# A change to a kernel

A Trainium2 kernel in raw Bass. Each change is traced through the code before it is run; then its result is given, and at the end why.

## The inputs

From the reference program:

~~~python
D_MODEL = 1024
BATCH = 1
SEQ = 256
DEPTH = 1
DEC_BATCH = 1
DEC_SEQ = 1024
PAST_LEN = 256
GRID_W = 64
D_ATT = 512
N_HEADS_ATT = 8
HEAD_DIM = 64
WIN_H = 8
WIN_W = 16
BAND_W = 2 * WIN_W
ATT_QBLOCK = 128
ATT_SCALE = HEAD_DIM ** -0.5
NEG_INF = -1e30
D_RG = 512
N_RG_BLOCKS = 8
RG_BLOCK = D_RG // N_RG_BLOCKS
CONV_W = 4
CONV_PAD_L = 2
CONV_PAD_R = 1
RG_C = 8.0
D_IN = 3 * D_ATT + 2 * D_RG
D_MIX = D_ATT + D_RG
N_KEYS = 128
N_EXPERTS = N_KEYS * N_KEYS
PEER_HEADS = 8
PEER_D_KEY = 256
PEER_D_HALF = PEER_D_KEY // 2
PEER_TOPK = 16
PEER_CHUNK = 128
RMS_EPS = 1e-6
kernel_name = "hybrid_natten_rglru_peer_diffusion_step"
_drawn_inputs = setup_inputs
def setup_inputs(seed: int = 0) -> dict:
    key = jax.random.key(seed)
    ks = jax.random.split(key, 26)
    nrm = lambda k, shape, s: jax.random.normal(k, shape, jnp.float32) * s
    lam_u = jax.random.uniform(ks[18], (DEPTH, 2, D_RG), jnp.float32, minval=0.9, maxval=0.999)
    return {
        "x_prompt": nrm(ks[0], (BATCH, SEQ, D_MODEL), 1.0),
        "x_sample": nrm(ks[1], (DEC_BATCH, DEC_SEQ, D_MODEL), 1.0),
        "c": nrm(ks[2], (DEC_BATCH, D_MODEL), 1.0),
        "cache_k": nrm(ks[3], (DEC_BATCH, DEPTH, PAST_LEN, N_HEADS_ATT, HEAD_DIM), 1.0),
        "cache_v": nrm(ks[4], (DEC_BATCH, DEPTH, PAST_LEN, N_HEADS_ATT, HEAD_DIM), 1.0),
        "state_rglru": nrm(ks[5], (DEC_BATCH, DEPTH, 2, D_RG), 0.5),
        "c_ctx": nrm(ks[6], (D_MODEL,), 1.0),
        "w_mod": nrm(ks[7], (DEPTH, D_MODEL, 6 * D_MODEL), 0.5 * D_MODEL ** -0.5),
        "b_mod": nrm(ks[8], (DEPTH, 6 * D_MODEL), 0.02),
        "norm_mix_w": 1.0 + nrm(ks[9], (DEPTH, D_MODEL), 0.02),
        "w_in": nrm(ks[10], (DEPTH, D_MODEL, D_IN), D_MODEL ** -0.5),
        "rpb": nrm(ks[11], (DEPTH, N_HEADS_ATT, 2 * WIN_H - 1, 2 * WIN_W - 1), 0.1),
        "conv_w": nrm(ks[12], (DEPTH, CONV_W, D_RG), CONV_W ** -0.5),
        "conv_b": nrm(ks[13], (DEPTH, D_RG), 0.02),
        "rg_w_a": nrm(ks[14], (DEPTH, 2, N_RG_BLOCKS, RG_BLOCK, RG_BLOCK), RG_BLOCK ** -0.5),
        "rg_b_a": nrm(ks[15], (DEPTH, 2, D_RG), 0.02),
        "rg_w_i": nrm(ks[16], (DEPTH, 2, N_RG_BLOCKS, RG_BLOCK, RG_BLOCK), RG_BLOCK ** -0.5),
        "rg_b_i": nrm(ks[17], (DEPTH, 2, D_RG), 0.02),
        "rg_lambda": jnp.log(lam_u) - jnp.log1p(-lam_u),
        "w_out": nrm(ks[19], (DEPTH, D_MIX, D_MODEL), D_MIX ** -0.5),
        "norm_ffn_w": 1.0 + nrm(ks[20], (DEPTH, D_MODEL), 0.02),
        "peer_w_q": nrm(ks[21], (DEPTH, D_MODEL, PEER_HEADS * PEER_D_KEY), D_MODEL ** -0.5),
        "peer_sub_keys": nrm(ks[22], (DEPTH, 2, N_KEYS, PEER_D_HALF), PEER_D_HALF ** -0.5),
        "peer_u": nrm(ks[23], (DEPTH, N_EXPERTS, D_MODEL), D_MODEL ** -0.5),
        "peer_v": nrm(ks[24], (DEPTH, N_EXPERTS, D_MODEL), 0.5),
        "norm_f_w": 1.0 + nrm(ks[25], (D_MODEL,), 0.02),
    }
def setup_inputs(seed=0):
    import zlib
    import numpy as np
    out = dict(_drawn_inputs(seed))
    spreads = {}
    factors = {'cache_k': 3.426,
     'cache_v': 2.861,
     'state_rglru': 6.07,
     'norm_mix_w': 2.859,
     'rpb': 8.0,
     'rg_b_a': 8.0,
     'rg_b_i': 6.837,
     'norm_ffn_w': 4.646,
     'norm_f_w': 2.803}
    for name, (base, spread) in spreads.items():
        noise = np.random.default_rng([zlib.crc32(name.encode()), seed]).standard_normal(out[name].shape)
        drawn = base * np.exp(spread * noise) if base else spread * noise
        out[name] = __import__('jax').numpy.asarray(drawn.astype(out[name].dtype))
    for name, factor in factors.items():
        out[name] = (out[name] * factor).astype(out[name].dtype)
    return out
~~~

## The kernel

This version passes the check below. Parts that the changes do not touch are left out, as marked.

~~~python
from contextlib import ExitStack
import numpy as np
import concourse.bass as bass
from concourse import mybir
FP32 = mybir.dt.float32
FP32R = mybir.dt.float32r
U32 = mybir.dt.uint32
I32 = mybir.dt.int32
ALU = mybir.AluOpType
ACT = mybir.ActivationFunctionType
AX = mybir.AxisListType.X
P = 128
D = 1024
KD = D // P
LATENT, CONTEXT = 1024, 256
T = LATENT + CONTEXT
TILES = T // P
LATENT_TILES = LATENT // P
DENSE_TILES, GATHER_TILES = 6, 4
CHUNKS = ((0, 512), (512, 512), (1024, 256))
SLAB = 512
HEADS, HD = 8, 64
GRID_W, WIN_H, WIN_W = 64, 8, 16
ROW_OFFSETS = 2 * WIN_H
# ... lines 25 to 28 left out
RG_TILES = 4
N_KEYS = 128
PEER_HEADS = 8
TOPK = 16
# ... lines 33 to 35 left out
class Chain:
    def __init__(self, engine, semaphore):
        self.engine, self.semaphore, self.n = engine, semaphore, 0
    def step(self, instruction):
        instruction.then_inc(self.semaphore, 1)
        self.n += 1
    def wait(self):
        self.engine.wait_ge(self.semaphore, self.n)
    def link(self, instruction):
        self.step(instruction)
        self.wait()
    def reset(self):
        self.engine.sem_clear(self.semaphore)
        self.n = 0
class Scope:
    def __init__(self, nc, stage):
        self.nc, self.stage, self.stack, self.semaphores = nc, stage, ExitStack(), []
    def __enter__(self):
        return self
    def __exit__(self, *error):
        return self.stack.__exit__(*error)
    def sb(self, name, shape, dtype=FP32):
        return self.stack.enter_context(self.nc.sbuf_tensor(f"{self.stage}_{name}", shape, dtype))
    def psum(self, name, shape):
        return self.stack.enter_context(self.nc.psum_tensor(f"{self.stage}_{name}", shape, FP32))
    def sem(self, name):
        semaphore = self.stack.enter_context(self.nc.semaphore(f"{self.stage}_{name}"))
        self.semaphores.append(semaphore)
        return semaphore
    def block(self, clear=False):
        if clear:
            self.stack.callback(self.clear_semaphores)
        return self.stack.enter_context(self.nc.Block())
    def clear_semaphores(self):
        for semaphore in self.semaphores:
            self.nc.sync.sem_clear(semaphore)
def constants_and_modulation(nc, io, keep, scratch):
    RING = 3
# ... lines 74 to 81 left out
        slab = s.sb("slab", [P, RING, KD, SLAB])
        gate = s.sb("gate", [P, 2, 2, D])
        col_ps = [s.psum(f"col_ps{n}", [P, SLAB]) for n in range(2)]
        gate_ps = [s.psum(f"gate_ps{n}", [P, SLAB]) for n in range(4)]
        small_in = s.sem("small_in")
        slab_in = [s.sem(f"slab_in{n}") for n in range(RING)]
# ... lines 88 to 94 left out
        own = s.sem("own_vector")
        own_pool = s.sem("own_pool")
        gate_out = s.sem("gate_out")
        block = s.block(clear=True)
# ... lines 99 to 115 left out
        def _(pool):
            c = Chain(pool, own_pool)
            c.link(nc.gpsimd.memset(keep["ident"][:, :], 0.0))
            c.link(nc.gpsimd.affine_select(out=keep["ident"][:, :], in_=keep["ident"][:, :],
                                           compare_op=ALU.not_equal, fill=1.0, base=0,
                                           pattern=[[-1, P]], channel_multiplier=1))
            c.link(nc.gpsimd.iota(keep["iota_int"][:, :], pattern=[[1, P]], base=0, channel_multiplier=0))
            c.link(nc.gpsimd.tensor_copy(keep["iota"][:, :], keep["iota_int"][:, :]))
        @block.scalar
        def _(act):
            act.wait_ge(small_in, 80)
            nc.scalar.activation(silu[:, :, :], cond[:, :, :], ACT.Silu).then_inc(silu_ready, 1)
# ... lines 128 to 179 left out
def input_norm(nc, io, keep, hT):
    with Scope(nc, "norm") as s:
# ... lines 182 to 187 left out
        ps = [s.psum(f"ps{n}", [P, KD, P]) for n in range(2)]
# ... lines 189 to 196 left out
        own = s.sem("own_vector")
        block = s.block()
# ... lines 199 to 203 left out
        def _(sp):
            def load(i, _):
                for j in range(2):
                    sp.wait_ge(xn_ready, 2 * i)
                    sp.dma_start(x[:, j, :], io["x"][2 * i + j]).then_inc(x_in[j], 16)
            pairs(sp, load)
        @block.scalar
        def _(act):
            act.wait_ge(eps_ready, 1)
            def body(i, _):
                c = Chain(act, own_act)
                for j in range(2):
                    act.wait_ge(x_in[j], 16 * i + 16)
                    c.link(nc.scalar.activation(square[:, j, :], x[:, j, :], ACT.Square, accum_out=total[:, j:j + 1]))
                    nc.scalar.activation(total[:, j:j + 1], total[:, j:j + 1], ACT.Sqrt, scale=1.0 / D,
                                         bias=eps[:, 0:1]).then_inc(root_ready, 1)
# ... lines 220 to 228 left out
        def _(pe):
            def body(i, _):
                for j in range(2):
                    pe.wait_ge(xn_ready, 2 * i + j + 1)
                    pe.wait_ge(placed, 2 * i)
                    for k in range(KD):
                        last = nc.tensor.transpose(ps[j][:, k, :], xn[:, j, k * P:(k + 1) * P], keep["ident"][:, :])
                    last.then_inc(turned, 1)
            pairs(pe, body)
        @block.vector
        def _(dve):
            nc.vector.memset(eps[:, :], EPS).then_inc(eps_ready, 1)
            def body(i, cnd):
                for j in range(2):
                    dve.wait_ge(root_ready, 2 * i + j + 1)
                    nc.vector.reciprocal(rstd[:, j:j + 1], total[:, j:j + 1]).then_inc(rstd_ready, 1)
                for j in range(2):
                    dve.wait_ge(turned, 2 * i + j + 1)
                    for k in range(KD):
                        last = nc.vector.tensor_scalar(
                            hT[:, k, bass.ts(2 * i + j, P)], ps[j][:, k, :], keep["factor"][:, 0, k, cnd:cnd + 1],
# ... lines 250 to 356 stand in the diff
        decays_ready = s.sem("decays_ready")
        ratio_ready = s.sem("ratio_ready")
        root_ready = s.sem("root_ready")
# ... lines 360 to 483 stand in the diff
        q_own = s.sb("q_own", [P, HEADS, P])
        score = s.sb("score", [P, 2, SPAN + PAST])
        prob = s.sb("prob", [P, 2, SPAN + PAST])
        probT = s.sb("probT", [P, 2, 7, P])
        low = s.sb("low", [P, HEADS])
        total = s.sb("total", [P, HEADS])
        share = s.sb("share", [P, HEADS])
# ... lines 491 to 511 left out
        own = s.sem("own_vector")
        block = s.block()
# ... lines 514 to 526 left out
        def _(sp):
            sp.dma_start(k_ctx[:, :, :], io["k_ctxT"]).then_inc(ctx_in, 16)
            sp.dma_start(v_ctx[:, :, :], io["v_ctx"].rearrange("l p n -> p l n")).then_inc(ctx_in, 16)
            sp.wait_ge(bias_ready, 1)
            for half in range(2):
                sp.dma_start(bias[half * 64:half * 64 + 64, :, half:half + 15, :], io["rel_bias"]).then_inc(bias_in, 16)
        @block.gpsimd
        def _(pool):
# ... lines 535 to 538 left out
            pool.sem_inc(bias_ready, 1)
            nc.gpsimd.memset(q_own[:, :, :], 0.0).then_inc(zeroed, 1)
            pool.wait_ge(bias_in, 32)
            rows = HEADS * ROW_OFFSETS
# ... lines 543 to 549 left out
            pool.sem_inc(bias_ready, 1)
            pool.wait_ge(s_taken, 4 * HEADS)
# ... lines 552 to 554 left out
            pool.sem_inc(bias_ready, 1)
        @block.tensor
        def _(pe):
            pe.wait_ge(ctx_in, 32)
            def body(n, b, key0, _, width, __):
                pe.wait_ge(q_ready, n + 1)
                keys = parts(width)
                def scores(h):
                    pe.wait_ge(s_taken, 8 * n + h - 1) if h >= 2 else pe.wait_ge(s_taken, 8 * n)
# ... lines 564 to 571 stand in the diff
                    pe.wait_ge(prob_ready, 8 * n + h + 1)
                    pe.wait_ge(probT_ready, 8 * n + h)
                    for i, (at, w) in enumerate(keys):
                        last = nc.tensor.transpose(t_ps[0:w, i * P:(i + 1) * P], prob[:, h % 2, at:at + w],
                                                   keep["ident"][:, :])
# ... lines 577 to 607 left out
        def _(act):
            def body(n, b, key0, _, width, __):
                full = width + PAST
                keys = parts(width)
                def exp(h):
# ... lines 613 to 615 left out
                    nc.scalar.activation(prob[:, h % 2, 0:full], score[:, h % 2, 0:full], ACT.Exp,
                                         bias=low[:, h:h + 1], accum_out=total[:, h:h + 1]).then_inc(prob_ready, 1)
# ... lines 618 to 636 left out
                nc.scalar.activation(catT[:, 0:4, bass.ds(b * P, P)], a_ps[:, :].rearrange("p (j q) -> p j q", q=P),
                                     ACT.Copy).then_inc(att_placed, 1)
            tiles(act, body)
        @block.vector
        def _(dve):
            dve.wait_ge(zeroed, 1)
            def body(n, b, key0, offset, width, generation):
                c = Chain(dve, own)
# ... lines 645 to 651 stand in the diff
                if width:
                    dve.wait_ge(bias_ready, 1 + generation)
                for h in range(HEADS):
                    dve.wait_ge(s_made, 8 * n + h + 1)
                    dve.wait_ge(prob_ready, 8 * n + h - 1) if h >= 2 else dve.wait_ge(prob_ready, 8 * n)
                    if width:
                        c.step(nc.vector.tensor_tensor(
# ... lines 659 to 663 left out
                    dve.sem_inc(s_taken, 1)
# ... lines 665 to 670 left out
                nc.vector.tensor_tensor(att[:, :].rearrange("p (h d) -> p h d", h=HEADS),
                                        o_ps[:, :].rearrange("p (h d) -> p h d", h=HEADS),
                                        share[:, :].unsqueeze(2).broadcast_to([P, HEADS, HD]),
                                        ALU.mult).then_inc(att_ready, 1)
# ... lines 675 to 678 left out
def out_projection(nc, io, keep, catT, scratch):
    with Scope(nc, "out") as s:
# ... lines 681 to 693 left out
        w_in = s.sem("w_in")
# ... lines 695 to 707 left out
        own = s.sem("own_vector")
        block = s.block()
# ... lines 710 to 751 left out
                        last = nc.tensor.transpose(t_ps[j][:, k, :], xn[:, j, k * P:(k + 1) * P], keep["ident"][:, :])
# ... lines 753 to 758 left out
            def copy(i):
                for j in range(2):
                    act.wait_ge(projected, 2 * i)
                    nc.scalar.activation(cat[:, j, :, :], catT[:, :, bass.ds((2 * i + j) * P, P)], ACT.Copy)\
                      .then_inc(cat_ready, 1)
# ... lines 764 to 806 left out
    SLABS = PEER_HEADS // 2
# ... lines 808 to 810 left out
        slab = s.sb("slab", [P, 2, KD, SLAB])
# ... lines 812 to 832 left out
        slab_in = [s.sem(f"slab_in{n}") for n in range(2)]
        slab_done = [s.sem(f"slab_done{n}") for n in range(2)]
# ... lines 835 to 845 left out
        e_ready = s.sem("e_ready")
# ... lines 847 to 851 left out
        own = s.sem("own_vector")
        block = s.block()
# ... lines 854 to 1071 left out
def place_weights(nc, io, keep, scratch, first, second, weight, tiles):
    BATCH, BATCHES = 4, 4
    STEP = BATCH * BATCHES
    with Scope(nc, "place") as s:
        mine = s.sb("mine", [P, 3, P])
        cols = s.sb("cols", [P, 3, P])
# ... lines 1078 to 1080 left out
        ps = [s.psum(f"ps{n}", [P, SLAB]) for n in range(BATCHES)]
# ... lines 1082 to 1085 left out
        made = s.sem("made")
        placed = s.sem("placed")
        stored = [s.sem(f"stored{n}") for n in range(2)]
        own = s.sem("own_vector")
        block = s.block()
# ... lines 1091 to 1126 left out
        def _(pool):
            def body(t, j, m, before):
                for b in range(BATCHES):
                    at = m * STEP + b * BATCH
                    pool.wait_ge(hot_ready, BATCHES * before + b + 1)
                    nc.gpsimd.tensor_tensor(
                        hot[:, b, 0, :, :], hot[:, b, 0, :, :],
                        cols[:, 2, bass.ds(at, BATCH)].unsqueeze(2).broadcast_to([P, BATCH, N_KEYS]),
                        ALU.mult).then_inc(left_ready, 1)
            walk(pool, None, body)
# ... lines 1137 to 1141 left out
                    last = nc.tensor.transpose(turn_ps[:, n * P:(n + 1) * P], mine[:, n, :], keep["ident"][:, :])
# ... lines 1143 to 1153 left out
        def _(act):
            def start(t, j, i):
                act.wait_ge(stored[j], 16 * i)
            def body(t, j, m, before):
                for b in range(BATCHES):
                    act.wait_ge(made, BATCHES * before + b + 1 + BATCHES)
                    nc.scalar.activation(grid[j][:, :, bass.ds(m * STEP + b * BATCH, BATCH)],
                                         ps[b][:, :].rearrange("p (t n) -> p n t", t=BATCH), ACT.Copy)\
                      .then_inc(placed, 1)
            walk(act, start, body)
        @block.sync
        def _(sp):
            g = scratch["g"].rearrange("b a t -> a b t")
            with sp.Fori(0, tiles // 2) as i:
                for j in range(2):
                    sp.wait_ge(placed, (2 * i + j + 1) * per_tile + BATCHES)
                    sp.dma_start(g[:, :, bass.ds((2 * i + j) * P, P)], grid[j][:, :, :]).then_inc(stored[j], 16)
            for j in range(2):
                sp.wait_ge(stored[j], 16 * (tiles // 2))
def experts(nc, io, scratch, expert_id, share):
    ROUNDS, PAIR = N_KEYS // 2, 2
    TOK = DENSE_TILES * P
    HALF = TOK // 2
    BATCH, RING = 8, 4
    PER_TILE = SLOTS // BATCH
    with Scope(nc, "exp") as s:
        xT = [s.sb(f"xT_{n}", [P, KD, TOK], FP32R) for n in ("hi", "lo")]
        u = [s.sb(f"u_{n}", [P, 2, KD, P], FP32R) for n in ("hi", "lo")]
        v = [s.sb(f"v_{n}", [P, 2, PAIR, D], FP32R) for n in ("hi", "lo")]
        w = [s.sb(f"w_{n}", [P, 2, PAIR, TOK], FP32R) for n in ("hi", "lo")]
        acc = s.sb("acc", [P, DENSE_TILES, D])
# ... lines 1185 to 1195 left out
        gelu = s.sb("gelu", [P, 2, BATCH])
# ... lines 1197 to 1223 left out
        gelu_ready = s.sem("gelu_ready")
# ... lines 1225 to 1228 left out
        block = s.block()
# ... lines 1230 to 1403 left out
        def _(dve):
# ... lines 1405 to 1417 left out
            def body(r, parity, tile):
# ... lines 1419 to 1466 left out
                D, X = dot_product, add_row
# ... lines 1468 to 1482 left out
def final_norm(nc, io, scratch):
    with Scope(nc, "last") as s:
# ... lines 1485 to 1493 left out
        w_in = s.sem("w_in")
# ... lines 1495 to 1501 left out
        own = s.sem("own_vector")
        block = s.block()
# ... lines 1504 to 1508 left out
        def _(sp):
            sp.dma_start(norm_w[:, :], io["norm_f"].partition_broadcast(P)).then_inc(w_in, 16)
            sp.dma_start(gate[:, :, :], scratch["gate"][1]).then_inc(w_in, 16)
# ... lines 1512 to 1521 left out
            for j in range(2):
                sp.wait_ge(y_out[j], 16 * TILES // 2)
        @block.scalar
        def _(act):
            act.wait_ge(x2_ready, 1)
            def body(i, _):
                c = Chain(act, own_act)
                for j in range(2):
                    act.wait_ge(x2_ready, 2 * i + j + 2)
                    c.link(nc.scalar.activation(square[:, :], f[:, j, :], ACT.Square, accum_out=total[:, j:j + 1]))
                    nc.scalar.activation(total[:, j:j + 1], total[:, j:j + 1], ACT.Sqrt, scale=1.0 / D,
                                         bias=eps[:, 0:1]).then_inc(root_ready, 1)
                c.reset()
            pairs(act, body)
        @block.vector
        def _(dve):
            nc.vector.memset(eps[:, :], EPS).then_inc(x2_ready, 1)
            dve.wait_ge(w_in, 32)
            def body(i, cnd):
                c = Chain(dve, own)
                for j in range(2):
# ... lines 1543 to 1545 left out
                    nc.vector.tensor_tensor(f[:, j, :], f[:, j, :], x1[:, j, :], ALU.add).then_inc(x2_ready, 1)
                for j in range(2):
# ... lines 1548 to 1550 left out
                    nc.vector.scalar_tensor_tensor(y[:, j, :], f[:, j, :], rstd[:, j:j + 1], norm_w[:, :],
                                                   ALU.mult, ALU.mult).then_inc(y_ready, 1)
                c.reset()
            pairs(dve, body)
def program(nc, io, stop=99):
    scratch = {name: nc.dram_tensor(f"scratch_{name}", shape, FP32).ap() for name, shape in SCRATCH.items()}
    with Scope(nc, "keep") as s:
        keep = {
            "ident": s.sb("ident", [P, P]),
# ... lines 1560 to 1563 left out
        }
        constants_and_modulation(nc, io, keep, scratch)
        if stop <= 1: return
# ... lines 1567 to 1579 stand in the diff
            out_projection(nc, io, keep, catT, scratch)
            if stop <= 6: return
        with Scope(nc, "peer") as r:
            expert_id = r.sb("expert_id", [P, GATHER_TILES * SLOTS], I32)
            share = r.sb("share", [P, GATHER_TILES * SLOTS])
            with Scope(nc, "routes") as q:
                first = q.sb("first", [P, TILES * PEER_HEADS // 2, 2 * TOPK])
# ... lines 1587 to 1599 left out
    arrays, io = laid_out(inputs), {}
    for name, a in arrays.items():
        io[name] = nc.dram_tensor(f"in_{name}", a.shape, mybir.dt.from_np(a.dtype), kind="ExternalInput").ap()
    for name, shape in OUTPUTS.items():
        io[name] = nc.dram_tensor(f"out_{name}", shape, FP32, kind="ExternalOutput").ap()
# ... lines 1605 to 1611 left out
def laid_out(inputs):
    a = {k: np.asarray(x) for k, x in inputs.items()}
    def columns(rows):
        rows = np.atleast_2d(rows)
        return np.ascontiguousarray(rows.reshape(rows.shape[0], -1, P).transpose(2, 0, 1))
    w_in = a["w_in"][0].reshape(D, 5, 512)
    blocks = np.zeros((RG_TILES, P, 4, P), np.float32)
    for n, w in enumerate((a["rg_w_a"][0, 0], a["rg_w_i"][0, 0], a["rg_w_a"][0, 1], a["rg_w_i"][0, 1])):
        for b in range(8):
            at = 64 * (b % 2)
# ... lines 1622 to 1625 left out
    toeplitz = rpb[:, :, k_col - q_col + GRID_W - 1]
    out = {
        "x": np.concatenate([a["x_sample"][0], a["x_prompt"][0]]).reshape(TILES, P, D),
        "cond": np.ascontiguousarray(columns(np.stack([a["c"][0], a["c_ctx"]])).transpose(0, 2, 1)),
        "w_mod": a["w_mod"][0],
        "b_mod": a["b_mod"][0],
# ... lines 1632 to 1638 stand in the diff
        "rg_blocks": blocks,
        "rg_cols": columns(np.concatenate([a["conv_w"][0], a["conv_b"], a["rg_b_a"][0], a["rg_b_i"][0],
                                           a["rg_lambda"][0], a["state_rglru"][0, 0]])),
        "w_out": a["w_out"][0],
        "w_q": a["peer_w_q"][0],
        "keysT": np.ascontiguousarray(a["peer_sub_keys"][0].transpose(2, 0, 1)),
# ... lines 1645 to 1650 left out
~~~

## The check

Each version is built for the chip and then run in the instruction-level simulator with its race detector on. The run must end, and the outputs must be finite and agree with the reference within bounds. A version can fail by a data race, a semaphore race, a deadlock, NaN or inf, wrong values, a read of memory that it has not written, or a refusal by the build. The simulator fills memory that was never written with NaN and refuses most reads of bytes that still belong to an earlier tile.

## Change 1, to the kernel above

~~~diff
--- before.py
+++ after.py
@@ -250,107 +250,45 @@
                             keep["mod_cols"][:, 0, k, cnd:cnd + 1], ALU.mult, ALU.add)
                     last.then_inc(placed, 1)
             pairs(dve, body)
-def input_projection(nc, io, hT, fused, v):
+RG = dict(conv=0, conv_bias=4, bias_a=5, bias_i=7, lam=9, state=11, decay=13, decay_neg=15)
+RG_ROWS, RG_ALL = 13, 17
+X0, Y0, Q0, K0 = 1, 5, 9, 13
+def projection_and_rg_lru(nc, io, keep, hT, fused, v):
     w_in = io["w_in"].rearrange("(j p) n -> p j n", p=P)
+    segments = ((0, LATENT), (LATENT, CONTEXT))
+    HALF = SLAB // 2
+    SLABS, SLOTS_PER_SLAB = 4, 8
+    PRODUCTS = 4 * len(CHUNKS)
+    V_UNITS = 2 * TILES
     with Scope(nc, "proj") as s:
-        slab = s.sb("slab", [P, 2, KD, SLAB])
+        slab = [s.sb(f"slab{n}", [P, KD, HALF]) for n in range(2)]
         k_out = s.sb("k_out", [P, 2, SLAB])
-        ps = [s.psum(f"ps{n}", [P, SLAB]) for n in range(6)]
-        slab_in = [s.sem(f"slab_in{n}") for n in range(2)]
-        slab_done = [s.sem(f"slab_done{n}") for n in range(2)]
-        made = s.sem("made")
-        taken = [s.sem("taken_act"), s.sem("taken_dve")]
-        v_made = s.sem("v_made")
-        v_taken = s.sem("v_taken")
-        stored = s.sem("stored")
-        block = s.block()
-        VK = TILES + 2
-        @block.sync
-        def _(sp):
-            with sp.Fori(0, 2) as a:
-                for n in range(2):
-                    sp.wait_ge(slab_done[n], a)
-                    sp.dma_start(slab[:, n, :, :], w_in[:, :, bass.ts(2 * a + n, SLAB)]).then_inc(slab_in[n], 16)
-            for n in range(2):
-                sp.wait_ge(slab_done[n], 2)
-                at = (4, 1)[n] * SLAB
-                sp.dma_start(slab[:, n, :, :], w_in[:, :, at:at + SLAB]).then_inc(slab_in[n], 16)
-            sp.wait_ge(v_taken, VK)
-            for t in range(2):
-                sp.dma_start(io["new_v"][t * P:(t + 1) * P, :], v[:, LATENT_TILES + t, :]).then_inc(stored, 16)
-                sp.dma_start(io["new_k"][t * P:(t + 1) * P, :], k_out[:, t, :]).then_inc(stored, 16)
-            sp.wait_ge(stored, 64)
-        @block.tensor
-        def _(pe):
-            with pe.Fori(0, 2) as a:
-                for n in range(2):
-                    pe.wait_ge(slab_in[n], 16 * a + 16)
-                    for ct in range(4):
-                        turn = 4 * n + ct
-                        pe.wait_ge(taken[turn % 2], 4 * a + turn // 2)
-                        for k in range(KD):
-                            for c, (at, width) in enumerate(CHUNKS):
-                                last = nc.tensor.matmul(ps[3 * (turn % 2) + c][:, 0:width],
-                                                        slab[:, n, k, ct * P:(ct + 1) * P],
-                                                        hT[:, k, at:at + width], start=(k == 0), stop=(k == KD - 1))
-                        last.then_inc(made, 1)
-                    pe.wait_ge(made, 8 * a + 4 * n + 4)
-                    pe.sem_inc(slab_done[n], 1)
-            pe.wait_ge(taken[0], 8)
-            pe.wait_ge(taken[1], 8)
-            for i in range(VK):
-                t = i if i < TILES else i - 2
-                if i == 0 or i == TILES:
-                    pe.wait_ge(slab_in[i // TILES], 48)
-                if i >= 4:
-                    pe.wait_ge(v_taken, i - 3)
-                for k in range(KD):
-                    last = nc.tensor.matmul(ps[i % 4][:, :], hT[:, k, t * P:(t + 1) * P], slab[:, i // TILES, k, :],
-                                            start=(k == 0), stop=(k == KD - 1))
-                last.then_inc(v_made, 1)
-        @block.scalar
-        def _(act):
-            with act.Fori(0, 2) as a:
-                for turn in range(0, 8, 2):
-                    act.wait_ge(made, 8 * a + turn + 1)
-                    for c, (at, width) in enumerate(CHUNKS):
-                        last = nc.scalar.activation(fused[:, 8 * a + turn, at:at + width], ps[c][:, 0:width], ACT.Copy)
-                    last.then_inc(taken[0], 1)
-        @block.vector
-        def _(dve):
-            with dve.Fori(0, 2) as a:
-                for turn in range(1, 8, 2):
-                    dve.wait_ge(made, 8 * a + turn + 1)
-                    for c, (at, width) in enumerate(CHUNKS):
-                        last = nc.vector.tensor_copy(fused[:, 8 * a + turn, at:at + width], ps[3 + c][:, 0:width])
-                    last.then_inc(taken[1], 1)
-            for i in range(VK):
-                dve.wait_ge(v_made, i + 1)
-                out = v[:, i, :] if i < TILES else k_out[:, i - TILES, :]
-                nc.vector.tensor_copy(out, ps[i % 4][:, :]).then_inc(v_taken, 1)
-RG_COLUMNS = dict(conv=0, conv_bias=4, bias_a=5, bias_i=7, decay=9, state=11)
-def rg_lru(nc, io, fused, catT):
-    segments = ((0, LATENT), (LATENT, CONTEXT))
-    with Scope(nc, "rg") as s:
-        cols = s.sb("cols", [P, 13, RG_TILES])
-        now = s.sb("now", [P, 13])
-        decay = s.sb("decay", [P, 2])
-        decay_neg = s.sb("decay_neg", [P, 2])
-        work = s.sb("work", [P, 4, 2])
+        cols = s.sb("cols", [P, RG_ALL, RG_TILES])
+        taps = s.sb("taps", [P, 5])
+        now = s.sb("now", [P, RG_ALL])
+        work = s.sb("work", [P, 4, 2, RG_TILES])
         weights = s.sb("weights", [P, 4, P])
         states = s.sb("states", [P, 2, RG_TILES])
-        xc = s.sb("xc", [P, T])
         r = s.sb("r", [P, T])
         i_gate = s.sb("i_gate", [P, T])
         a_t = s.sb("a_t", [P, T])
         q_t = s.sb("q_t", [P, T])
         h = [s.sb("h_fwd", [P, T]), s.sb("h_bwd", [P, T])]
-        gelu = s.sb("gelu", [P, T])
-        ps = [s.psum(f"ps{n}", [P, 3 * SLAB]) for n in range(2)]
+        ps = [s.psum(f"ps{n}", [P, SLAB]) for n in range(6)]
+        gate_ps = [s.psum(f"gate_ps{n}", [P, SLAB]) for n in range(2)]
+        slab_in = [s.sem(f"slab_in{n}") for n in range(2)]
+        made = s.sem("made")
+        taken = s.sem("taken")
+        v_made = s.sem("v_made")
+        v_taken = s.sem("v_taken")
+        k_turned = s.sem("k_turned")
+        k_taken = s.sem("k_taken")
+        stored = s.sem("stored")
         cols_in = s.sem("cols_in")
         weights_in = s.sem("weights_in")
         e_ready = s.sem("e_ready")
         decay_asked = s.sem("decay_asked")
+        now_ready = s.sem("now_ready")
         conv_ready = s.sem("conv_ready")
         product = s.sem("product")
         gates_ready = s.sem("gates_ready")
@@ -360,124 +298,239 @@
         scanned = s.sem("scanned")
         gelu_ready = s.sem("gelu_ready")
         tile_done = s.sem("tile_done")
-        stored = s.sem("stored")
         own_act = s.sem("own_act")
         own = s.sem("own_vector")
         block = s.block()
+        def v_units(slot):
+            return [u for u in range(V_UNITS) if u * SLOTS_PER_SLAB // V_UNITS == slot]
         @block.sync
         def _(sp):
-            sp.dma_start(cols[:, :, :], io["rg_cols"]).then_inc(cols_in, 16)
-            with sp.Fori(0, RG_TILES) as ct:
-                sp.wait_ge(product, 4 * ct)
+            def load_half(a, n):
+                sp.dma_start(slab[n][:, :, :], w_in[:, :, bass.ds(a * SLAB + n * HALF, HALF)]).then_inc(slab_in[n], 16)
+            def load_weights(ct):
                 sp.dma_start(weights[:, :, :], io["rg_blocks"][ct]).then_inc(weights_in, 16)
+            sp.dma_start(cols[:, 0:RG_ROWS, :], io["rg_cols"]).then_inc(cols_in, 16)
+            load_half(0, 0)
+            load_half(0, 1)
+            load_weights(0)
+            sp.wait_ge(made, 2)
+            load_half(1, 0)
+            sp.wait_ge(made, 4)
+            load_half(1, 1)
+            with sp.Fori(1, SLABS) as a:
+                sp.wait_ge(made, 4 * a + 2)
+                load_half(a + 1, 0)
+                sp.wait_ge(product, PRODUCTS * a)
+                load_weights(a)
+                sp.wait_ge(made, 4 * a + 4)
+                load_half(a + 1, 1)
+            sp.wait_ge(v_taken, V_UNITS)
+            sp.wait_ge(k_taken, 2)
+            for t in range(2):
+                sp.dma_start(io["new_v"][t * P:(t + 1) * P, :], v[:, LATENT_TILES + t, :]).then_inc(stored, 16)
+                sp.dma_start(io["new_k"][t * P:(t + 1) * P, :], k_out[:, t, :]).then_inc(stored, 16)
             sp.wait_ge(tile_done, RG_TILES)
             sp.dma_start(io["new_state"], states[:, :, :]).then_inc(stored, 16)
-            sp.wait_ge(stored, 16)
+            sp.wait_ge(stored, 80)
         @block.tensor
         def _(pe):
-            with pe.Fori(0, RG_TILES) as ct:
-                pe.wait_ge(weights_in, 16 * ct + 16)
-                pe.wait_ge(conv_ready, ct + 1)
-                for n in range(4):
-                    if n >= 2:
-                        pe.wait_ge(gates_ready, 4 * ct + n - 1)
+            def gate_products(ct, slot):
+                if slot == 0:
+                    pe.wait_ge(weights_in, 16 * ct + 16)
+                    pe.wait_ge(conv_ready, ct + 1)
+                for g in (2 * slot, 2 * slot + 1):
+                    if g < PRODUCTS:
+                        at, width = CHUNKS[g % 3]
+                        pe.wait_ge(gates_ready, PRODUCTS * ct + g + 1)
+                        nc.tensor.matmul(gate_ps[g % 2][:, 0:width], weights[:, g // 3, :],
+                                         fused[:, ct, at:at + width], start=True, stop=True).then_inc(product, 1)
+            def features(a, slot):
+                ct, half = slot // 2, slot % 2
+                if half == 0:
+                    if ct % 2 == 0:
+                        pe.wait_ge(slab_in[ct // 2], 16 * a + 16)
+                    pe.wait_ge(taken, 4 * a + ct + 1)
+                for k in range(half * KD // 2, (half + 1) * KD // 2):
+                    for c, (at, width) in enumerate(CHUNKS):
+                        last = nc.tensor.matmul(ps[3 * (ct % 2) + c][:, 0:width],
+                                                slab[ct // 2][:, k, ct % 2 * P:(ct % 2 + 1) * P],
+                                                hT[:, k, at:at + width], start=(k == 0), stop=(k == KD - 1))
+                if half == 1:
+                    last.then_inc(made, 1)
+            for slot in range(SLOTS_PER_SLAB):
+                features(0, slot)
+            with pe.Fori(1, SLABS) as a:
+                for slot in range(SLOTS_PER_SLAB):
+                    gate_products(a - 1, slot)
+                    features(a, slot)
+            for slot in range(SLOTS_PER_SLAB):
+                gate_products(RG_TILES - 1, slot)
+                for u in v_units(slot):
+                    t, half = u % TILES, u // TILES
+                    if t == 0:
+                        pe.wait_ge(slab_in[half], 16 * (SLABS + 1))
+                    if u < 6:
+                        pe.wait_ge(taken, 4 * SLABS + 2)
                     else:
-                        pe.wait_ge(gates_ready, 4 * ct)
-                    for at, width in CHUNKS:
-                        last = nc.tensor.matmul(ps[n % 2][:, at:at + width], weights[:, n, :], xc[:, at:at + width],
-                                                start=True, stop=True)
-                    last.then_inc(product, 1)
+                        pe.wait_ge(v_taken, u - 5)
+                    for k in range(KD):
+                        last = nc.tensor.matmul(ps[u % 6][:, 0:HALF], hT[:, k, t * P:(t + 1) * P], slab[half][:, k, :],
+                                                start=(k == 0), stop=(k == KD - 1))
+                    last.then_inc(v_made, 1)
+            pe.wait_ge(v_taken, V_UNITS)
+            for t in range(2):
+                for j in range(4):
+                    last = nc.tensor.transpose(ps[t][:, j * P:(j + 1) * P],
+                                               fused[:, K0 + j, LATENT + t * P:LATENT + (t + 1) * P],
+                                               keep["ident"][:, :])
+                last.then_inc(k_turned, 1)
         @block.scalar
         def _(act):
-            with act.Fori(0, RG_TILES) as ct:
+            act.sem_inc(taken, 2)
+            act.sem_inc(gates_ready, 2)
+            def copy_features(a, slot):
+                if slot % 2:
+                    ct = slot // 2
+                    act.wait_ge(made, 4 * a + ct + 1)
+                    for c, (at, width) in enumerate(CHUNKS):
+                        last = nc.scalar.activation(fused[:, X0 + 4 * a + ct, at:at + width],
+                                                    ps[3 * (ct % 2) + c][:, 0:width], ACT.Copy)
+                    last.then_inc(taken, 1)
+            def copy_v(_, slot):
+                for u in v_units(slot):
+                    t, half = u % TILES, u // TILES
+                    act.wait_ge(v_made, u + 1)
+                    nc.scalar.activation(v[:, t, half * HALF:(half + 1) * HALF], ps[u % 6][:, 0:HALF], ACT.Copy)\
+                      .then_inc(v_taken, 1)
+            def tile(ct, copy):
                 c = Chain(act, own_act)
-                act.wait_ge(decay_asked, ct + 1)
-                nc.scalar.activation(work[:, 1, :], work[:, 0, :], ACT.Exp, scale=-1.0).then_inc(e_ready, 1)
-                act.wait_ge(tile_done, ct)
-                nc.scalar.activation(gelu[:, :], fused[:, 12 + ct, :], ACT.Gelu_apprx_tanh).then_inc(gelu_ready, 1)
-                for d in range(2):
-                    if d == 1:
-                        act.wait_ge(scanned, 2 * ct + 1)
-                    act.wait_ge(product, 4 * ct + 2 * d + 1)
-                    c.link(nc.scalar.activation(r[:, :], ps[0][:, 0:T], ACT.Sigmoid,
-                                                bias=now[:, RG_COLUMNS["bias_a"] + d:RG_COLUMNS["bias_a"] + d + 1]))
-                    act.sem_inc(gates_ready, 1)
-                    act.wait_ge(product, 4 * ct + 2 * d + 2)
-                    nc.scalar.activation(i_gate[:, :], ps[1][:, 0:T], ACT.Sigmoid,
-                                         bias=now[:, RG_COLUMNS["bias_i"] + d:RG_COLUMNS["bias_i"] + d + 1])\
-                      .then_inc(gates_ready, 1)
-                    nc.scalar.activation(a_t[:, :], r[:, :], ACT.Exp, scale=decay[:, d:d + 1])
-                    nc.scalar.activation(q_t[:, :], r[:, :], ACT.Tanh, scale=decay_neg[:, d:d + 1])\
+                act.wait_ge(now_ready, ct + 1)
+                def sigmoids(slot):
+                    for g in (2 * slot, 2 * slot + 1):
+                        n, (at, width) = g // 3, CHUNKS[g % 3]
+                        d, out, row = n // 2, (r, i_gate)[n % 2], (RG["bias_a"], RG["bias_i"])[n % 2] + n // 2
+                        if g == 6:
+                            act.wait_ge(ratio_ready, 2 * ct + 1)
+                        if g == 9:
+                            act.wait_ge(scanned, 2 * ct + 1)
+                        if g == 0 and not isinstance(ct, int):
+                            act.wait_ge(scanned, 2 * ct)
+                        if g == 0 and isinstance(ct, int) and ct > 0:
+                            act.wait_ge(scanned, 2 * ct)
+                        act.wait_ge(product, PRODUCTS * ct + g + 1)
+                        c.link(nc.scalar.activation(out[:, at:at + width], gate_ps[g % 2][:, 0:width], ACT.Sigmoid,
+                                                    bias=now[:, row:row + 1]))
+                        act.sem_inc(gates_ready, 1)
+                def decays(d):
+                    decay, decay_neg = RG["decay"] + d, RG["decay_neg"] + d
+                    nc.scalar.activation(a_t[:, :], r[:, :], ACT.Exp, scale=now[:, decay:decay + 1])
+                    nc.scalar.activation(q_t[:, :], r[:, :], ACT.Tanh, scale=now[:, decay_neg:decay_neg + 1])\
                       .then_inc(decays_ready, 1)
+                def root(d):
                     act.wait_ge(ratio_ready, 2 * ct + d + 1)
                     nc.scalar.activation(q_t[:, :], q_t[:, :], ACT.Sqrt, scale=2.0).then_inc(root_ready, 1)
+                a = ct + 1
+                sigmoids(0); copy(a, 0)
+                sigmoids(1); copy(a, 1)
+                sigmoids(2); decays(0); copy(a, 2)
+                root(0); sigmoids(3); copy(a, 3)
+                sigmoids(4); copy(a, 4)
+                sigmoids(5); decays(1); copy(a, 5)
+                root(1); copy(a, 6)
+                copy(a, 7)
+                act.wait_ge(taken, 4 * (ct + 2) + 2)
+                nc.scalar.activation(fused[:, Y0 + ct, :], fused[:, Y0 + ct, :], ACT.Gelu_apprx_tanh)\
+                  .then_inc(gelu_ready, 1)
                 c.reset()
+            act.wait_ge(decay_asked, 1)
+            nc.scalar.activation(work[:, 1, :, :], work[:, 0, :, :], ACT.Exp, scale=-1.0).then_inc(e_ready, 1)
+            for slot in range(SLOTS_PER_SLAB):
+                copy_features(0, slot)
+            with act.Fori(0, RG_TILES - 1) as ct:
+                tile(ct, copy_features)
+            tile(RG_TILES - 1, copy_v)
         @block.vector
         def _(dve):
             dve.wait_ge(cols_in, 16)
-            with dve.Fori(0, RG_TILES) as ct:
-                c = Chain(dve, own)
-                dve.wait_ge(product, 4 * ct)
-                c.link(nc.vector.tensor_copy(now[:, :], cols[:, :, ct]))
-                col = lambda n: now[:, n:n + 1]
-                lam = now[:, 9:11]
-                c.link(nc.vector.tensor_scalar_mul(work[:, 2, :], lam, -1.0))
-                c.link(nc.vector.tensor_tensor(work[:, 0, :], lam, work[:, 2, :], ALU.max))
-                dve.sem_inc(decay_asked, 1)
-                dve.wait_ge(e_ready, ct + 1)
-                z, z2, tmp, acc = work[:, 0, :], work[:, 2, :], work[:, 3, :], work[:, 1, :]
-                c.link(nc.vector.tensor_scalar_add(tmp, acc, 2.0))
-                c.link(nc.vector.reciprocal(tmp, tmp))
-                c.link(nc.vector.tensor_tensor(z, acc, tmp, ALU.mult))
-                c.link(nc.vector.tensor_tensor(z2, z, z, ALU.mult))
-                c.link(nc.vector.tensor_scalar(acc, z2, 1.0 / 17, 1.0 / 15, ALU.mult, ALU.add))
-                for odd in range(13, 0, -2):
-                    c.link(nc.vector.tensor_tensor(acc, acc, z2, ALU.mult))
-                    c.link(nc.vector.tensor_scalar_add(acc, acc, 1.0 / odd))
-                c.link(nc.vector.tensor_tensor(acc, acc, z, ALU.mult))
-                c.link(nc.vector.tensor_scalar(tmp, lam, 0.0, 8.0, ALU.min, ALU.mult))
-                c.link(nc.vector.tensor_scalar_mul(acc, acc, 16.0))
-                c.link(nc.vector.tensor_tensor(decay[:, :], tmp, acc, ALU.subtract))
-                c.link(nc.vector.tensor_tensor(decay_neg[:, :], acc, tmp, ALU.subtract))
-                x = fused[:, 8 + ct, :]
-                c.link(nc.vector.tensor_scalar(xc[:, :], x, col(2), col(4), ALU.mult, ALU.add))
+            c = Chain(dve, own)
+            lam = cols[:, RG["lam"]:RG["lam"] + 2, :]
+            z, acc, z2, tmp = [work[:, n, :, :] for n in range(4)]
+            c.link(nc.vector.tensor_scalar_mul(z2, lam, -1.0))
+            c.link(nc.vector.tensor_tensor(z, lam, z2, ALU.max))
+            dve.sem_inc(decay_asked, 1)
+            dve.wait_ge(e_ready, 1)
+            c.link(nc.vector.tensor_scalar_add(tmp, acc, 2.0))
+            c.link(nc.vector.reciprocal(tmp, tmp))
+            c.link(nc.vector.tensor_tensor(z, acc, tmp, ALU.mult))
+            c.link(nc.vector.tensor_tensor(z2, z, z, ALU.mult))
+            c.link(nc.vector.tensor_scalar(acc, z2, 1.0 / 17, 1.0 / 15, ALU.mult, ALU.add))
+            for odd in range(13, 0, -2):
+                c.link(nc.vector.tensor_tensor(acc, acc, z2, ALU.mult))
+                c.link(nc.vector.tensor_scalar_add(acc, acc, 1.0 / odd))
+            c.link(nc.vector.tensor_tensor(acc, acc, z, ALU.mult))
+            c.link(nc.vector.tensor_scalar(tmp, lam, 0.0, 8.0, ALU.min, ALU.mult))
+            c.link(nc.vector.tensor_scalar_mul(acc, acc, 16.0))
+            c.link(nc.vector.tensor_tensor(cols[:, RG["decay"]:RG["decay"] + 2, :], tmp, acc, ALU.subtract))
+            c.link(nc.vector.tensor_tensor(cols[:, RG["decay_neg"]:RG["decay_neg"] + 2, :], acc, tmp, ALU.subtract))
+            def convolve(c, ct):
+                c.link(nc.vector.tensor_copy(taps[:, :], cols[:, 0:5, ct]))
+                tap_col = lambda n: taps[:, n:n + 1]
+                c.link(nc.vector.tensor_scalar(fused[:, ct, :], fused[:, X0 + ct, :], tap_col(2), tap_col(4),
+                                               ALU.mult, ALU.add))
                 for tap, shift in ((0, -2), (1, -1), (3, 1)):
                     for at, width in segments:
                         lo, hi = at + max(0, -shift), at + width - max(0, shift)
                         c.step(nc.vector.scalar_tensor_tensor(
-                            xc[:, lo:hi], fused[:, 8 + ct, lo + shift:hi + shift], col(tap), xc[:, lo:hi],
-                            ALU.mult, ALU.add))
+                            fused[:, ct, lo:hi], fused[:, X0 + ct, lo + shift:hi + shift], tap_col(tap),
+                            fused[:, ct, lo:hi], ALU.mult, ALU.add))
                     c.wait()
                 dve.sem_inc(conv_ready, 1)
+            dve.wait_ge(taken, 1 + 2)
+            convolve(c, 0)
+            c.reset()
+            def tile(ct, is_last):
+                c = Chain(dve, own)
+                c.link(nc.vector.tensor_copy(now[:, :], cols[:, :, ct]))
+                dve.sem_inc(now_ready, 1)
                 for d in range(2):
-                    dve.wait_ge(gates_ready, 4 * ct + 2 * d + 2)
-                    c.step(nc.vector.tensor_tensor(i_gate[:, :], i_gate[:, :], xc[:, :], ALU.mult))
+                    dve.wait_ge(gates_ready, PRODUCTS * ct + 6 * d + 6 + 2)
+                    c.step(nc.vector.tensor_tensor(i_gate[:, :], i_gate[:, :], fused[:, ct, :], ALU.mult))
                     dve.wait_ge(decays_ready, 2 * ct + d + 1)
                     c.link(nc.vector.tensor_scalar_add(r[:, :], q_t[:, :], 1.0))
                     c.link(nc.vector.reciprocal(r[:, :], r[:, :]))
                     nc.vector.tensor_tensor(q_t[:, :], q_t[:, :], r[:, :], ALU.mult).then_inc(ratio_ready, 1)
                     dve.wait_ge(root_ready, 2 * ct + d + 1)
                     c.link(nc.vector.tensor_tensor(i_gate[:, :], i_gate[:, :], q_t[:, :], ALU.mult))
-                    for (at, width), first in zip(segments, (col(11 + d), 0.0)):
+                    for (at, width), first in zip(segments, (now[:, RG["state"] + d:RG["state"] + d + 1], 0.0)):
                         cut = slice(at, at + width) if d == 0 else \
                             slice(at + width - 1, at - 1 if at else None, -1)
                         c.step(nc.vector.tensor_tensor_scan(h[d][:, cut], a_t[:, cut], i_gate[:, cut], first,
                                                             ALU.mult, ALU.add))
                     c.wait()
                     dve.sem_inc(scanned, 1)
+                    if d == 0 and not is_last:
+                        convolve(c, ct + 1)
                 edge = (T - 1, LATENT)
                 for d in range(2):
                     c.step(nc.vector.tensor_copy(states[:, d, bass.ds(ct, 1)], h[d][:, edge[d]:edge[d] + 1]))
                 c.wait()
                 c.link(nc.vector.tensor_tensor(h[0][:, :], h[0][:, :], h[1][:, :], ALU.add))
                 dve.wait_ge(gelu_ready, ct + 1)
-                c.link(nc.vector.tensor_tensor(catT[:, 4 + ct, :], h[0][:, :], gelu[:, :], ALU.mult))
+                c.link(nc.vector.tensor_tensor(fused[:, Y0 + ct, :], h[0][:, :], fused[:, Y0 + ct, :], ALU.mult))
                 dve.sem_inc(tile_done, 1)
                 c.reset()
+            with dve.Fori(0, RG_TILES - 1) as ct:
+                tile(ct, False)
+            tile(RG_TILES - 1, True)
+            for t in range(2):
+                dve.wait_ge(k_turned, t + 1)
+                nc.vector.tensor_copy(k_out[:, t, :], ps[t][:, :]).then_inc(k_taken, 1)
+            dve.wait_ge(v_made, V_UNITS)
+            nc.vector.tensor_copy(hT[:, 4:8, :], fused[:, Y0:Y0 + 4, :])
 def attention(nc, io, keep, fused, v, catT):
     SPAN = 9 * GRID_W
     with Scope(nc, "att") as s:
-        bias = fused[:, 8:16, :].rearrange("p a t -> p (a t)")[:, 0:HEADS * ROW_OFFSETS * GRID_W]\
+        bias = fused[:, 0:8, :].rearrange("p a t -> p (a t)")[:, 0:HEADS * ROW_OFFSETS * GRID_W]\
             .rearrange("p (h j c) -> p h j c", h=HEADS, j=ROW_OFFSETS)
         k_ctx = s.sb("k_ctx", [P, 4, PAST])
         v_ctx = s.sb("v_ctx", [P, 2, 512])
@@ -564,8 +617,8 @@
                     for at in range(0, width, SLAB):
                         w = min(SLAB, width - at)
                         nc.tensor.matmul(s_ps[h % 2][:, at:at + w], q_own[:, h, :],
-                                         fused[:, 4 + h // 2, bass.ds(key0 + at, w)], start=True, stop=True)
-                    rhs = k_ctx[:, h // 2, :] if width else fused[:, 4 + h // 2, LATENT:T]
+                                         fused[:, K0 + h // 2, bass.ds(key0 + at, w)], start=True, stop=True)
+                    rhs = k_ctx[:, h // 2, :] if width else fused[:, K0 + h // 2, LATENT:T]
                     nc.tensor.matmul(s_ps[h % 2][:, width:width + PAST], q_own[:, h, :], rhs,
                                      start=True, stop=True).then_inc(s_made, 1)
                 def turn(h):
@@ -645,7 +698,7 @@
                 dve.wait_ge(s_made, 8 * n)
                 for half in range(2):
                     rows = slice(64 * half, 64 * half + 64)
-                    c.step(nc.vector.tensor_scalar_mul(q_own[rows, half::2, :], fused[rows, 0:4, bass.ds(b * P, P)],
+                    c.step(nc.vector.tensor_scalar_mul(q_own[rows, half::2, :], fused[rows, Q0:Q0 + 4, bass.ds(b * P, P)],
                                                        ATT_SCALE))
                 c.wait()
                 dve.sem_inc(q_ready, 1)
@@ -1567,13 +1620,11 @@
         with Scope(nc, "mix") as m:
             catT = m.sb("catT", [P, KD, T])
             with Scope(nc, "heads") as h:
-                fused = h.sb("fused", [P, 16, T])
+                fused = h.sb("fused", [P, K0 + 4, T])
                 v = h.sb("v", [P, TILES, SLAB])
                 input_norm(nc, io, keep, catT)
                 if stop <= 2: return
-                input_projection(nc, io, catT, fused, v)
-                if stop <= 3: return
-                rg_lru(nc, io, fused, catT)
+                projection_and_rg_lru(nc, io, keep, catT, fused, v)
                 if stop <= 4: return
                 attention(nc, io, keep, fused, v, catT)
             if stop <= 5: return
@@ -1632,7 +1683,7 @@
         "b_mod_cols": columns(a["b_mod"][0].reshape(6, D)),
         "norm_cols": columns(np.stack([a["norm_mix_w"][0], a["norm_ffn_w"][0]])),
         "norm_f": a["norm_f_w"],
-        "w_in": np.ascontiguousarray(w_in[:, [0, 1, 3, 4, 2]].reshape(D, -1)),
+        "w_in": np.ascontiguousarray(w_in[:, [3, 4, 0, 1, 2]].reshape(D, -1)),
         "rel_bias": np.ascontiguousarray(toeplitz.transpose(2, 0, 1, 3)),
         "k_ctxT": np.ascontiguousarray(a["cache_k"][0, 0].reshape(PAST, 4, P).transpose(2, 1, 0)),
         "v_ctx": a["cache_v"][0, 0].reshape(2, P, 512),
~~~

### Trace

1. The diff, hunk by hunk.
- `input_projection` and `rg_lru` merge into `projection_and_rg_lru`. Slabs become two tiles `[P, 8, 256]`. PSUM is `ps` (6 banks) and `gate_ps` (2). Semaphores added include `taken` (now one), `k_turned`, `k_taken` and `now_ready`. `xc`, `gelu`, `decay` and `decay_neg` go away, and rows of `fused`, `cols` and `now` replace them.
- The engine bodies are interleaved by slot: features of slab a with gate products of tile a-1, then v units with tile 3.
- `attention`: the bias view moves to `fused[:, 0:8]`, k to `K0`, q to `Q0`.
- `program`: `fused` gets 17 rows. `laid_out`: the column blocks become `[3, 4, 0, 1, 2]`.

2. Space. `fused` is 17·5120 = 87040, `v` 20480, `catT` 40960: 148480 bytes. The new scope has slabs 16384, `k_out` 4096, `weights` 2048, six T-wide rows 30720 and small tiles of about 520: 53768. The sum is 202248 plus the small `keep` tiles. Of those, the printed `ident`, `iota` and `iota_int` are 512 each, and the modulation columns are small. Usable space is about 212992, so roughly 8 to 9 KiB stays free. PSUM is 6 + 2 = 8 banks, exactly full.

3. Layout. Block order [x, y, q, k, v] puts slab 0 in rows 1-4, slab 1 in 5-8, slab 2 in 9-12, slab 3 in 13-16, and v is slab 4. That matches `X0, Y0, Q0, K0 = 1, 5, 9, 13`. `rg_cols` gives 4+1+2+2+2+2 = 13 rows, which matches `RG`; decay is 13-14 and its negative 15-16, both written by the vector engine before `now` is copied.

4. Does `convolve` destroy live rows? It reads row ct+1 and writes row ct. `convolve(c, ct + 1)` inside tile ct writes row ct+1, the x of tile ct, whose only reader was `convolve(ct)`, closed by `c.wait()`. Row ct, needed for d = 1, is untouched. No loss.

5. Slab loading. Each half serves two feature tiles. `sp.wait_ge(made, 2)` frees half 0 and `made` 4 frees half 1; in the loop, a = 1 waits for 6 and 8, a = 3 for 14 and 16. Loads 0..4 give each `slab_in` 80 = `16 * (SLABS + 1)`. Weights of tile a wait for `product` 12a. No two loads of one slab semaphore are in flight at once, since `made` implies the previous one landed.

6. Feature banks. `taken` starts at 2. Feature n = 4a+ct waits for `4 * a + ct + 1` = n+1, so n-1 copies are done and copy n-2 has freed the bank. First trip: 1 and 2 pass on the initial increment. n = 15 waits for 16. This is sound.

7. Gate banks. Product g waits for `gates_ready` 12ct+g+1 with base 2, hence sigmoid g-2 is done. The sigmoid follows `product` 12ct+g+1. The vector engine waits for 12ct+8 and 12ct+14, all six and all twelve sigmoids. `weights` index g//3 agrees with the `rg_blocks` order a0, i0, a1, i1.

8. Work buffers. `r` for d = 1 begins at g = 6 after `ratio_ready` 2ct+1, whose instruction is the last reader of `r`. `i_gate` for d = 1 begins at g = 9 after `scanned` 2ct+1. `a_t` and `q_t` are rewritten after that. The next tile's g = 0 waits for `scanned` 2ct. `now` is overwritten only after `root_ready` and `gelu_ready` of the previous tile. All closed.

9. Progress through tile 0. ScalarE: sigmoids 0-5, `decays(0)`, `root(0)` waits on ratio 1. The vector engine needs `gates_ready` 8, already met. `sigmoids(4)` at g = 9 waits for `scanned` 1, which needs root 1, already issued. PE slots run at most a slot ahead, with no cycle. So the loop body runs.

10. End of each tile on ScalarE: `act.wait_ge(taken, 4 * (ct + 2) + 2)`. Increments of `taken` are `act.sem_inc(taken, 2)` and one per `copy_features` copy.
- Before the loop, `copy_features(0, slot)` makes 4 copies: 6.
- Tile 0 copies slab 1: 10; the wait asks 4·2+2 = 10.
- Tile 1: 14, asked 14. Tile 2: 18, asked 4·4+2 = 18.
- Last tile: `tile(RG_TILES - 1, copy_v)`, ct = 3, asks 4·5+2 = 22.

Does anything raise `taken` from 18 to 22 there? `copy_v` ends in `.then_inc(v_taken, 1)`, not `taken`. No other engine increments `taken`: PE only waits on it (`4 * SLABS + 2` = 18, itself the true final value), and the vector engine waits for 3. The line sits in `tile` with no condition on ct or `copy`. ScalarE therefore stays at that wait for ever.

11. Consequences. The last `Gelu_apprx_tanh` is never issued and `gelu_ready` stays at 3. The vector engine in `tile(3, True)` waits for `gelu_ready` 4. `tile_done` stays 3, so SP waits for `RG_TILES`. PE does finish v and the transposes, since `v_taken` reaches 20 before the stuck wait. The block never ends.

12. Could a different failure come before it? v units: u < 6 wait for `taken` 18, reached in tile 2; later units wait for `v_taken` u-5, which frees bank u%6. `ps[0]` for the transposes follows `v_taken` 20, and rows 13-16 are complete by `taken` 18. `own` and `own_act` are cleared only after their last link. Prelude names map as `z, acc, z2, tmp` to work 0..3, and ScalarE writes work 1 from work 0 as intended. DMAs into `cols[:, 0:RG_ROWS, :]` and vector writes to rows 13-16 are disjoint. The new operands are ordinary SBUF and PSUM ones on engines that may reach them; none involves GpSimd or DMA with PSUM.

13. The attention bias view needs 8192 elements, inside rows 0-6. It overlaps the Y rows, but the last vector copy moves `fused[:, Y0:Y0 + 4]` to `hT[:, 4:8]` first, after `v_made` 20 ended PE's reads of `hT`. This place is sound, though never reached.

14. Weighing. No data race, bad read or build refusal appears ahead of tile 3. The wait for 22 against a final count of 18 is certain on every schedule. The forecast is a deadlock on ScalarE at the end of the last tile, with the vector engine and SP stuck behind it.

Verdict before the run: it deadlocks (chance of passing: 2 in 100).

### Result

The version deadlocked.

~~~text
DeadlockException: Deadlock detected!
simulate(): machine quiescent with 7 timeline(s) still parked — deadlock:
  The program has branches, so an instruction said to be still to come may never run.
  Core 0: ACT is stuck at I-1729 (Activation, kernel.py:442): proj_taken (Sem129) is 18 and must be >= 22. Everything found on this core that adds to it has run; ACT I-1608 (Activation, kernel.py:396) is the last in program order.
  Core 0: PL is stuck at I-2036 (EventSemaphore, just before kernel.py:590): barrier_Pool_Activation_PE_DVE_SP_gather (Sem96) is 1 and must be >= 4. SP I-2033 (Drain, just before kernel.py:581) would add 1, but comes 6 instructions after I-863, where SP is stuck; 26 more instructions would add to it.
  Core 0: SP is stuck at I-863 (DMACopy, kernel.py:330): proj_k_taken (Sem133) is 0 and must be >= 2. DVE I-2018 (TensorCopy, kernel.py:527) would add 1, but comes 3 instructions after I-2013, where DVE is stuck; 1 more instruction would add to it.
  Core 0: DVE is stuck at I-2013 (TensorTensor, kernel.py:519): proj_gelu_ready (Sem147) is 3 and must be >= 4. ACT I-1729 (Activation, kernel.py:442) would add 1, but ACT is stuck at it.
  Core 0: PE is stuck at I-2030 (EventSemaphore, just after kernel.py:383): barrier_Pool_Activation_PE_DVE_SP_release (Sem97) is 0 and must be >= 1. PL I-2037 (EventSemaphore, just before kernel.py:590) would add 4, but comes 1 instruction after I-2036, where PL is stuck; 6 more instructions would add to it.
~~~

## Why change 1 failed

Another version passed the same check. Against the failing version:

~~~diff
--- before.py
+++ after.py
@@ -413,10 +413,6 @@
                             act.wait_ge(ratio_ready, 2 * ct + 1)
                         if g == 9:
                             act.wait_ge(scanned, 2 * ct + 1)
-                        if g == 0 and not isinstance(ct, int):
-                            act.wait_ge(scanned, 2 * ct)
-                        if g == 0 and isinstance(ct, int) and ct > 0:
-                            act.wait_ge(scanned, 2 * ct)
                         act.wait_ge(product, PRODUCTS * ct + g + 1)
                         c.link(nc.scalar.activation(out[:, at:at + width], gate_ps[g % 2][:, 0:width], ACT.Sigmoid,
                                                     bias=now[:, row:row + 1]))
@@ -438,7 +434,7 @@
                 sigmoids(5); decays(1); copy(a, 5)
                 root(1); copy(a, 6)
                 copy(a, 7)
-                act.wait_ge(taken, 4 * (ct + 2) + 2)
+                act.wait_ge(taken, 4 + ct + 1 + 2)
                 nc.scalar.activation(fused[:, Y0 + ct, :], fused[:, Y0 + ct, :], ACT.Gelu_apprx_tanh)\
                   .then_inc(gelu_ready, 1)
                 c.reset()
~~~

The message parks ACT at I-1729: `proj_taken` is 18 and must be >= 22. The wait is `act.wait_ge(taken, 4 * (ct + 2) + 2)` at the end of `tile`.

`taken` gets 2 from `act.sem_inc(taken, 2)`, 4 from `copy_features(0, slot)` and 4 in each of the three loop trips, since every trip passes `copy_features`: 2 + 16 = 18. The trips ask 10, 14 and 18. The last call is `tile(RG_TILES - 1, copy_v)`, where copies raise `v_taken` only, yet ct = 3 asks 4·5+2 = 22.

The fourth Gelu never issues, so DVE waits for `gelu_ready` 4 at 3, never reaches its `k_out` copies, and SP stays at `k_taken` 0. PE finished and waits at the closing barrier.

The repair's `4 + ct + 1 + 2` asks 7 to 10, exactly the count once feature 4+ct, row `Y0 + ct`, has been copied. That cures the fault and still orders the Gelu's read after its row's write. The deciding rule is arithmetic in the code: a wait above the total of all increments never passes. The Trainium skill's "Debugging Trainium Hangs" lists unsatisfiable semaphore waits as a cause of hangs, so a chip would hang too (not run).

The trace in hindsight. Step 10 decided it: 18 against 22, with `copy_v` raising another semaphore. The message confirms both numbers, and `gelu_ready` at 3.

Step 11 is false in "`tile_done` stays 3, so SP waits for `RG_TILES`". SP stops earlier, at `sp.wait_ge(k_taken, 2)`, with the value 0, because DVE never reaches the `k_out` copies. That line stands before the `tile_done` wait.

Step 9 is too tight in "PE slots run at most a slot ahead": slots 6 and 7 have no gate products, and `features(a, 6)` waits only for the copy made in slot 3, so PE can be in slot 7 while ScalarE is still in slot 5. No cycle follows from that. Step 11's claim that PE finishes is settled: PE is at the barrier. Step 8 leans for the next tile on the `scanned` 2ct wait at g = 0. The passing version lacks it, and `act.wait_ge(now_ready, ct + 1)`, raised after the previous tile's scans, already gives that order. The passing run also supports the space sum and the checks of steps 12 and 13 in the simulator.

To carry over. When a loop body becomes a shared function whose last call is peeled off with a different callback, total the increments of every semaphore the body waits on for that last call. Here the peeled call swapped `copy_features` for `copy_v`, while the wait's threshold kept growing by 4.
